# A change to a kernel

A Trainium2 kernel in raw Bass. Each change is traced through the code before it is run; then its result is given, and at the end why.

## The inputs

From the reference program:

~~~python
D_MODEL = 1024
BATCH = 1
SEQ = 256
DEPTH = 2
GRID_W = 64
CTX_LEN = 256
CHUNK = 128
Q_BLOCK = 128
ROPE_THETA = 10000.0
EPS = 1e-6
A_GROUPS = 4
A_GROUP_DIM = 128
A_WIDTH = A_GROUPS * A_GROUP_DIM
B_HEADS = 4
B_KV_HEADS = 2
B_HEAD_DIM = 128
B_Q_WIDTH = B_HEADS * B_HEAD_DIM
B_KV_WIDTH = B_KV_HEADS * B_HEAD_DIM
AB_IN_WIDTH = 2 * A_WIDTH + B_Q_WIDTH + 2 * B_KV_WIDTH
AB_OUT_WIDTH = A_WIDTH + B_Q_WIDTH
C_HEADS = 8
C_Q_RANK = 384
C_KV_RANK = 256
C_NOPE = 128
C_ROPE = 64
C_V = 128
D_FF = 2816
N_EXPERTS = 8
TOP_K = 2
D_FF_EXPERT = 3584
kernel_name = 'hybrid_gmlp_gqa_mla_moe_diffusion_trunk'
_drawn_inputs = setup_inputs
def setup_inputs(seed: int = 0) -> dict:
    key = jax.random.key(seed)
    keys = iter(jax.random.split(key, 40))
    f32 = jnp.float32
    def normal(shape, scale):
        return jax.random.normal(next(keys), shape, f32) * scale
    def gain(shape):
        return 1.0 + normal(shape, 0.02)
    ne = (DEPTH + 1) // 2
    no = DEPTH // 2
    return {
        'x': normal((BATCH, SEQ, D_MODEL), 1.0),
        'c': normal((BATCH, D_MODEL), 1.0),
        'ctx': normal((BATCH, CTX_LEN, D_MODEL), 1.0),
        'c_ctx': normal((D_MODEL,), 1.0),
        'ada_w': normal((DEPTH, D_MODEL, 6 * D_MODEL), 0.5 * D_MODEL ** -0.5),
        'ada_b': normal((DEPTH, 6 * D_MODEL), 0.02),
        'g_pre_mix': gain((DEPTH, D_MODEL)),
        'g_post_mix': gain((DEPTH, D_MODEL)),
        'g_pre_ffn': gain((DEPTH, D_MODEL)),
        'g_post_ffn': gain((DEPTH, D_MODEL)),
        'ab_w_in': normal((ne, D_MODEL, AB_IN_WIDTH), D_MODEL ** -0.5),
        'a_norm_g': gain((ne, A_WIDTH)),
        'a_ws': normal((ne, A_GROUPS, CHUNK, CHUNK), CHUNK ** -0.5),
        'a_bs': normal((ne, A_GROUPS, CHUNK), 0.02),
        'b_qnorm_g': gain((ne, B_HEAD_DIM)),
        'b_knorm_g': gain((ne, B_HEAD_DIM)),
        'ab_w_out': normal((ne, AB_OUT_WIDTH, D_MODEL), AB_OUT_WIDTH ** -0.5),
        'ffn_w_in': normal((ne, D_MODEL, 2 * D_FF), D_MODEL ** -0.5),
        'ffn_w_out': normal((ne, D_FF, D_MODEL), D_FF ** -0.5),
        'mla_w_dq': normal((no, D_MODEL, C_Q_RANK), D_MODEL ** -0.5),
        'mla_qnorm_g': gain((no, C_Q_RANK)),
        'mla_w_uq': normal((no, C_Q_RANK, C_HEADS * (C_NOPE + C_ROPE)), C_Q_RANK ** -0.5),
        'mla_w_dkv': normal((no, D_MODEL, C_KV_RANK + C_ROPE), D_MODEL ** -0.5),
        'mla_kvnorm_g': gain((no, C_KV_RANK)),
        'mla_w_ukv': normal((no, C_KV_RANK, C_HEADS * (C_NOPE + C_V)), C_KV_RANK ** -0.5),
        'mla_w_o': normal((no, C_HEADS * C_V, D_MODEL), (C_HEADS * C_V) ** -0.5),
        'moe_router': normal((no, D_MODEL, N_EXPERTS), D_MODEL ** -0.5),
        'moe_w_in': normal((no, N_EXPERTS, D_MODEL, 2 * D_FF_EXPERT), D_MODEL ** -0.5),
        'moe_w_out': normal((no, N_EXPERTS, D_FF_EXPERT, D_MODEL), D_FF_EXPERT ** -0.5),
    }
def setup_inputs(seed=0):
    import zlib
    import numpy as np
    out = dict(_drawn_inputs(seed))
    spreads = {}
    factors = {'g_pre_mix': 2.855,
     'g_post_mix': 2.866,
     'g_post_ffn': 5.996,
     'a_norm_g': 3.491,
     'a_bs': 3.044,
     'b_qnorm_g': 8.0,
     'b_knorm_g': 7.067,
     'mla_qnorm_g': 6.852,
     'mla_kvnorm_g': 3.679}
    for name, (base, spread) in spreads.items():
        noise = np.random.default_rng([zlib.crc32(name.encode()), seed]).standard_normal(out[name].shape)
        drawn = base * np.exp(spread * noise) if base else spread * noise
        out[name] = jnp.asarray(drawn.astype(out[name].dtype))
    for name, factor in factors.items():
        out[name] = (out[name] * factor).astype(out[name].dtype)
    return out
~~~

## The kernel

This version passes the check below. Parts that the changes do not touch are left out, as marked.

~~~python
from contextlib import ExitStack
import numpy as np
import concourse.bass as bass
from concourse import mybir
ALU = mybir.AluOpType
ACT = mybir.ActivationFunctionType
AXX = mybir.AxisListType.X
F32 = mybir.dt.float32
F32R = mybir.dt.float32r
BF16 = mybir.dt.bfloat16
I32 = mybir.dt.int32
U32 = mybir.dt.uint32
P = 128
D = 1024
KD = D // P
SEQ = 256
CTX = 256
NTOK = SEQ + CTX
NB = NTOK // P
LB = SEQ // P
GRID_W = 64
EPS = 1e-6
HD = 128
CROPE = 64
CQ, CKV = 384, 256
# ... lines 26 to 28 left out
UNIT = 2048
RAW = 6
SPL = 3
# ... lines 32 to 34 left out
N_ADA = 0
N_ABIN = N_ADA + 2 * 24
N_ABOUT = N_ABIN + 8
N_FIN = N_ABOUT + 4
N_FOUT = N_FIN + 22
N_MLA = N_FOUT + 11
N_MOE = N_MLA + 13
C_ID, C_TRI, C_IOTA = 0, 128, 256
C_CB, C_SB = 512, 768
C_CC, C_SC = 1024, 1152
C_SEL, C_BC, C_EPS, C_I8 = 1280, 1282, 1538, 1539
C_N = 1552
def constants():
# ... lines 48 to 52 left out
    row, col = (tok // GRID_W).astype(np.float32), (tok % GRID_W).astype(np.float32)
# ... lines 54 to 71 left out
def trunk(nc, x, c, ctx, c_ctx, ada_w, ada_b, g_pre_mix, g_post_mix, g_pre_ffn, g_post_ffn,
# ... lines 73 to 76 left out
    with es:
        def sb(name, shape, dt=F32):
            return es.enter_context(nc.sbuf_tensor(name, shape, dt))
        def sem(name):
            return es.enter_context(nc.semaphore(name))
        raw = [sb(f"raw{i}", [P, UNIT]) for i in range(RAW)]
        high = [sb(f"high{i}", [P, UNIT], F32R) for i in range(SPL)]
        low = [sb(f"low{i}", [P, UNIT], F32R) for i in range(SPL)]
        X = sb("X", [P, NB, D])
        ah = sb("ah", [P, KD * NTOK], F32R)
        al = sb("al", [P, KD * NTOK], F32R)
        tmp = sb("tmp", [P, 2 * 512])
        K = sb("K", [P, C_N])
        mixc = sb("mixc", [P, 1280])
        vec = sb("vec", [P, 64])
        modc = sb("modc", [P, 2, 2, 2, KD, 2])
        scol = sb("scol", [P, 2, 2, KD, 2])
        sc = sb("sc", [P, 160])
# ... lines 95 to 97 left out
        work = sb("work", [P, 11 * 1024])
        PS = es.enter_context(nc.psum_tensor("PS", [P, 8, 512], F32))
        gg_dram = nc.dram_tensor("gg_scratch", [6, P, D], F32).ap()
        ident = K[:, C_ID:C_ID + P]
        xn = work[:, 0:NB * D].rearrange("p (b d) -> p b d", b=NB)
        raw_loaded = [sem(f"raw_loaded{i}") for i in range(RAW)]
        high_made = sem("high_made")
        low_made = [sem(f"low_made{i}") for i in range(SPL)]
        unit_used = sem("unit_used")
        def load_unit(sp, n, src, it=0):
            if n >= RAW:
                m = makers(n)
                sp.wait_ge(low_made[n % SPL], m * ((n - RAW) // SPL + 1) + it * (2 * m))
            dst = raw[n % RAW][:, 0:src.shape[1] * src.shape[2]].rearrange("p (a n) -> p a n", a=src.shape[1])
            sp.dma_start(dst, src).then_inc(raw_loaded[n % RAW], 16)
        def split_high(act, n, it=0, width=UNIT):
            act.wait_ge(raw_loaded[n % RAW], 16 * (n // RAW + 1) + it * 16)
            if n >= SPL:
                act.wait_ge(unit_used, n - SPL + 1 + it * 6)
            act.activation(high[n % SPL][:, 0:width], raw[n % RAW][:, 0:width], ACT.Copy).then_inc(high_made, 1)
        def makers(n):
            return 2 if n % SPL == SPL - 1 else 1
        def split_low(eng, n, it, c0, c1):
            eng.wait_ge(high_made, n + 1 + it * 6)
            eng.tensor_tensor(low[n % SPL][:, c0:c1], raw[n % RAW][:, c0:c1],
                              high[n % SPL][:, c0:c1].bitcast(F32), ALU.subtract).then_inc(low_made[n % SPL], 1)
        def vector_low(dve, n, it=0, width=UNIT):
            split_low(dve, n, it, 0 if makers(n) == 1 else width // 2, width)
        def pool_low(pool, n, it=0, width=UNIT):
            split_low(pool, n, it, 0, width // 2)
        def unit_ready(pe, n, it=0):
            m = makers(n)
            pe.wait_ge(low_made[n % SPL], m * (n // SPL + 1) + it * (2 * m))
# ... lines 131 to 136 left out
        ahk = ah[:, :].rearrange("p (k t) -> p k t", k=KD)
        alk = al[:, :].rearrange("p (k t) -> p k t", k=KD)
# ... lines 139 to 161 left out
        hh = work[:, 6144:7168].rearrange("p (a n) -> p a n", a=2)
        yg = work[:, 7168:8192]
        SEL = work[:, 8192:8448].rearrange("p (b n) -> p b n", b=2)
        SELT = work[:, 8448:8704]
        RT = work[:, 8704:8768].rearrange("p (k n) -> p k n", k=KD)
        rs = work[:, 8768:9024]
        tab = work[:, 9024:9024 + 6 * (NE + 1)].rearrange("p (t b e) -> p t b e", t=3, b=LB)
        zero16 = work[:, 9216:9472].bitcast(BF16)
        anb, qgb, kgb = mixc[:, 0:512], mixc[:, 512:640], mixc[:, 640:768]
        wsT = mixc[:, 768:1280].rearrange("p (g i) -> p g i", g=4)
        XC = X[:, 2:4, :].rearrange("p b d -> p (b d)")
        sgf = tmp[:, :].rearrange("p (a n) -> p a n", a=2)
        fh = ah[:, 0:2048].rearrange("p (a t) -> p a t", a=4)
        fl = al[:, 0:2048].rearrange("p (a t) -> p a t", a=4)
        cqh, cql = (t[:, 0:768].rearrange("p (k t) -> p k t", k=3) for t in (ah, al))
        ckh, ckl = (t[:, 768:1792].rearrange("p (k t) -> p k t", k=2) for t in (ah, al))
        och, ocl = (t[:, 2048:4096].rearrange("p (k t) -> p k t", k=8) for t in (ah, al))
        xgh, xgl = (t[:, 0:1024].rearrange("p (k t) -> p k t", k=KD) for t in (ah, al))
        hth, htl = (t[:, 1024:2048].rearrange("p (a t) -> p a t", a=2) for t in (ah, al))
        s = {}
        for name in """consts_loaded pack_loaded x_loaded bias_loaded mixc_loaded gpost_loaded gg_loaded gg_stored0 gg_stored1
                rt_loaded out_stored
                pack_turned vec_ready silu_ready act_high act_ready rows_copied cols_done cols_ready
                gate_done gate_made ws_turned ws_ready dve_step
                gelu_made q_copied kv_copied gn_ms gn_root vn_ready mix_done gated cat_turned
                cat_high cat_low qk_turned qk_ready qn_ready kn_ready
                g_done u_done silu_made hid_made fd_high fd_ready
                c_copied c_turned c_scaled c_high c_ready kr_ready kr_turned kr_copied
                qr_done qr_copied qr_ready qr_turned qr_moved qn_done qn_moved kv_done kv_moved
# ... lines 191 to 222 stand in the diff
            dve.wait_ge(s["squared"], squares[2 * i] + nb)
            dve.tensor_scalar(sc[:, MS:MS + nb], sc[:, SS:SS + nb], 1.0 / D, EPS, ALU.mult, ALU.add).then_inc(s["mean_made"], 1)
# ... lines 225 to 269 stand in the diff
            dve.tensor_scalar(sc[:, MS:MS + nb], sc[:, SS:SS + nb], 1.0 / D, EPS, ALU.mult, ALU.add).then_inc(s["mean_made"], 1)
            dve.wait_ge(s["root_made"], 2 * i + 1 + 1)
# ... lines 272 to 281 stand in the diff
        PT = [[work[:, 6144:7168], work[:, 7168:8192]], [tmp[:, :], mixc[:, 0:1024]]]
        qrT = XC[:, 1024:2048].rearrange("p (h t) -> p h t", h=4)
        ATT = [dict(n=16, scale=HD ** -0.5), dict(n=16, scale=(HD + CROPE) ** -0.5)]
        MX, NBI, SUM, REC = 16, 32, 48, 64
        def att_keys(a, i):
            return (0, NTOK) if a == 1 or i < 8 else (SEQ, CTX)
        def att_pe(pe, a):
            m = att[a]
            n = ATT[a]["n"]
            def scores(i):
# ... lines 292 to 295 left out
                if a == 0:
                    h, t0 = (i // 2) % 4, (SEQ if i >= 8 else 0) + (i % 2) * P
# ... lines 298 to 303 left out
            def turn(i):
# ... lines 305 to 311 left out
                last.then_inc(m["turned"], 1)
            def values(h):
                k0, nk = att_keys(a, 2 * h)
                pe.wait_ge(m["pt"], 2 * h + 2)
                if h >= 2:
                    pe.wait_ge(m["low"], h - 1)
# ... lines 318 to 334 left out
        def att_act(act, a):
            m = att[a]
            n = ATT[a]["n"]
            def exp(i):
                nk = att_keys(a, i)[1]
                act.wait_ge(m["bias"], i + 1)
                if i >= 2:
                    act.wait_ge(m["turned"], i - 1)
                act.activation(PB[a][:, (i % 2) * 512:(i % 2) * 512 + nk], PS[:, i % 2, 0:nk], ACT.Exp,
                               bias=sc[:, NBI + i:NBI + i + 1], scale=ATT[a]["scale"],
                               accum_out=sc[:, SUM + i:SUM + i + 1]).then_inc(m["exp"], 1)
            def copy(i):
                nk = att_keys(a, i)[1]
                h = i // 2
                act.wait_ge(m["turned"], i + 1)
# ... lines 350 to 352 left out
                act.activation(pt[:, 0:nk // P, (i % 2) * P:(i % 2 + 1) * P],
                               PS[:, 2 + i % 2, 0:nk].rearrange("p (k q) -> p k q", q=P), ACT.Copy).then_inc(m["pt"], 1)
            def upper(h):
                act.wait_ge(m["o"], h + 1)
                act.activation(att_out(a, h, (ahk, och)), PS[:, 4 + h % 2, 0:256], ACT.Copy).then_inc(m["high"], 1)
# ... lines 358 to 364 left out
        def att_dve(dve, a, link):
            m = att[a]
            n = ATT[a]["n"]
            def peak(i):
# ... lines 369 to 371 left out
                dve.tensor_scalar(sc[:, NBI + i:NBI + i + 1], sc[:, MX + i:MX + i + 1], -ATT[a]["scale"], None,
                                  ALU.mult).then_inc(m["bias"], 1)
            def norm(i):
# ... lines 375 to 378 left out
                dve.tensor_scalar(p, p, sc[:, REC + i:REC + i + 1], None, ALU.mult).then_inc(m["p"], 1)
            def lower(h):
                dve.wait_ge(m["high"], h + 1)
                dve.tensor_tensor(att_out(a, h, (alk, ocl)), PS[:, 4 + h % 2, 0:256],
                                  att_out(a, h, (ahk, och)).bitcast(F32), ALU.subtract).then_inc(m["low"], 1)
# ... lines 384 to 398 left out
        MLA_W = [4 * CQ] * 2 + [4 * (CKV + CROPE)] * 2 + [1536] * 3 + [2048] * 2 + [2048] * 4
# ... lines 400 to 414 left out
        def _(sp):
            sp.dma_start(K[:, :], consts).then_inc(s["consts_loaded"], 16)
            pk = tmp[:, 0:P]
            for r, n, src in ((0, 8, c[0].rearrange("(k p) -> k p", p=P)), (8, 8, c_ctx.rearrange("(k p) -> k p", p=P)),
# ... lines 419 to 422 left out
                sp.dma_start(pk[r:r + n, :], src).then_inc(s["pack_loaded"], 16)
# ... lines 424 to 443 left out
            for j in range(9, 11):
                fin_pair(N_FIN + 2 * j, 0, j * 256)
            for j in range(11):
                load_unit(sp, N_FOUT + j, fout[:, 2 * j:2 * j + 2, :])
            for j in range(13):
                load_unit(sp, N_MLA + j, mla_src(j))
            def visit(v, e):
                wi, wo_ = rows_of(moe_w_in[0, e]), rows_of(moe_w_out[0, e])
                def up(n, it, col):
                    for j in range(4):
                        load_unit(sp, n + j, wi[:, 4 * (j % 2):4 * (j % 2) + 4, bass.ds(col + (j // 2) * D_FFE, FCH)], it)
                def down(n, it, blk):
                    for j in range(2):
                        load_unit(sp, n + j, wo_[:, bass.ds(blk + 2 * j, 2), :], it)
                up(U0, v * NCH, 0)
                with sp.Fori(0, 3) as i:
# ... lines 460 to 463 left out
            with sp.Fori(0, NE) as e:
                visit(e, e)
            sp.wait_ge(s["route_ready"], 1)
            with sp.Fori(0, NE) as e:
                n = sp.value_load(cnt[0:1, bass.ds(e, 1)], min_val=0, max_val=SEQ)
                with sp.If(n > P):
                    visit(e + NV, e)
                with sp.Else():
                    for j in range(6):
                        r = (N_MOE + j) % RAW
# ... lines 474 to 480 stand in the diff
        def _(pool):
            assert N_ADA == 0
            pool_low(pool, 2)
            pool_low(pool, 5)
# ... lines 485 to 499 stand in the diff
                    pool_low(pool, first, e * NCH + i)
                    pool_low(pool, first + 3, e * NCH + i)
            pool.wait_ge(s["route_ready"], 1)
            with pool.Fori(0, NE) as e:
                n = pool.value_load(cnt[0:1, bass.ds(e, 1)], min_val=0, max_val=SEQ)
                with pool.If(n > P):
                    with pool.Fori(0, NCH) as i:
                        pool_low(pool, first, (e + NV) * NCH + i)
                        pool_low(pool, first + 3, (e + NV) * NCH + i)
# ... lines 509 to 514 stand in the diff
                act.dma_start(X[:, 2 * b:2 * b + 2, :], src.rearrange("(b p) d -> p b d", p=P)).then_inc(s["x_loaded"], 16)
            for q in range(3):
                act.dma_start(modrows[32 * q + 4:32 * q + 5, :].rearrange("p (l a n) -> p l a n", l=2, n=512),
                              ada_b.rearrange("l (a q n) -> q l a n", q=3, n=512)[q:q + 1]).then_inc(s["bias_loaded"], 16)
            for j, g in enumerate((g_post_mix, g_post_ffn)):
                for l in range(2):
                    act.dma_start(gpost[:, 2 * j + l, :], g[l].partition_broadcast(P)).then_inc(s["gpost_loaded"], 16)
# ... lines 522 to 524 left out
            act.dma_start(work[:, 10240:10752].rearrange("p (g i) -> p g i", g=4),
# ... lines 526 to 529 left out
            act.activation(act4[:, :, 0:2], sil[:, :, :].rearrange("p s k -> p k s"), ACT.Copy).then_inc(s["act_high"], 1)
# ... lines 531 to 535 left out
            for n in range(N_ABIN, N_ABIN + 3):
# ... lines 537 to 541 left out
            for ch in range(4):
                for j in range(3 if ch == 0 else 2 * ch + 3, min(2 * ch + 5, 8)):
                    split_high(act, N_ABIN + j)
                act.wait_ge(unit_used, N_ABIN + 2 * ch + 2)
                for b in range(NB):
# ... lines 547 to 549 left out
                    else:
                        act.activation((Q, KV)[ch - 2][:, b, :], src, ACT.Copy).then_inc(s[("q_copied", "kv_copied")[ch - 2]], 1)
                if ch >= 2:
                    act.wait_ge(s["gn_ms"], ch - 1)
                    act.activation(sc[:, 96:112], sc[:, 96:112], ACT.Sqrt).then_inc(s["gn_root"], 1)
            for g in range(4):
                act.wait_ge(s["cat_turned"], g + 1)
                act.activation(ahk[:, g, :], PS[:, 2 + g % 2, :], ACT.Copy).then_inc(s["cat_high"], 1)
            for n in range(N_ABOUT, N_ABOUT + 3):
                split_high(act, n)
            for h in range(6):
                if h == 4:
                    act.wait_ge(s["gn_ms"], 3)
                    act.activation(sc[:, 96:104], sc[:, 96:104], ACT.Sqrt).then_inc(s["gn_root"], 1)
                act.wait_ge(s["qk_turned"], h + 1)
                act.activation(qT[:, h, :] if h < 4 else kT[:, h - 4, :], PS[:, 6 + h % 2, :], ACT.Copy).then_inc(s["qk_ready"], 1)
# ... lines 566 to 573 left out
            def ffn_silu(f0, it):
                if f0 % 2 == 0:
                    act.wait_ge(s["g_done"], f0 // 2 + 1 + it * 3)
                else:
                    act.wait_ge(unit_used, N_FIN + f0 + it * 6)
# ... lines 579 to 591 left out
            act.wait_ge(unit_used, N_FIN + 22)
            def hidden_high(f):
                act.wait_ge(s["hid_made"], f + 1)
                act.activation(fh[:, f % 4, :], HID[:, f, :], ACT.Copy).then_inc(s["fd_high"], 1)
# ... lines 596 to 608 left out
            act.wait_ge(unit_used, N_MLA + 2)
            for b in range(2):
                act.activation(cqn[:, b, :], PS[:, b, 0:CQ], ACT.Copy).then_inc(s["c_copied"], 1)
            act.wait_ge(unit_used, N_MLA + 4)
            for b in range(NB):
                act.activation(ckvn[:, b, :], PS[:, 2 + b, 0:CKV], ACT.Copy).then_inc(s["c_copied"], 1)
                act.activation(kr2[:, b, 0:CROPE], PS[:, 2 + b, CKV:CKV + CROPE], ACT.Copy).then_inc(s["c_copied"], 1)
# ... lines 616 to 618 left out
            act.activation(sc[:, 96:102], sc[:, 96:102], ACT.Sqrt).then_inc(s["gn_root"], 1)
            for k in range(5):
                act.wait_ge(s["c_scaled"], k + 1)
                dst = cqh[:, k, :] if k < 3 else ckh[:, k - 3, :]
                act.activation(dst, tmp[:, (k % 2) * 512:(k % 2) * 512 + (256 if k < 3 else 512)], ACT.Copy).then_inc(s["c_high"], 1)
            act.wait_ge(s["kr_turned"], 1)
            act.activation(krT, PS[:, 7, :], ACT.Copy).then_inc(s["kr_copied"], 1)
            for b in range(2):
                act.wait_ge(s["qr_done"], b + 1)
                act.activation(qrt[:, b, :], PS[:, b, :], ACT.Copy).then_inc(s["qr_copied"], 1)
            for h in range(8):
                act.wait_ge(*((s["qn_done"], h + 1) if h < 7 else (unit_used, N_MLA + 7)))
                act.activation(qnT[:, h, :], PS[:, 2 + h % 4, 0:256], ACT.Copy).then_inc(s["qn_moved"], 1)
            for n in range(N_MLA + 7, N_MLA + 9):
                split_high(act, n, 0, MLA_W[n - N_MLA])
            for p in range(4):
                act.wait_ge(s["qr_turned"], p + 1)
                act.activation(qrT[:, p, :], PS[:, 6 + p % 2, 0:256], ACT.Copy).then_inc(s["qr_moved"], 1)
            for j in range(16):
                act.wait_ge(*((s["kv_done"], j + 1) if j < 15 else (unit_used, N_MLA + 9)))
                dst = knT[:, j, :] if j < 8 else V1[:, (j - 8) // 2, ((j - 8) % 2) * 512:((j - 8) % 2 + 1) * 512]
                act.activation(dst, PS[:, j % 6, :], ACT.Copy).then_inc(s["kv_moved"], 1)
            for n in range(N_MLA + 9, N_MLA + 12):
                split_high(act, n)
            att_act(act, 1)
            act.wait_ge(att[1]["o"], 8)
            act.dma_start(GGm, gg_dram[4]).then_inc(s["gg_loaded"], 16)
            split_high(act, N_MLA + 12)
# ... lines 647 to 653 stand in the diff
            def tokens(g, hf):
                act.wait_ge(s["xg_scaled"], g * 2 + hf + 1)
                act.activation(xgh[:, 4 * hf:4 * hf + 4, :].rearrange("p k t -> p (k t)"),
                               tmp[:, hf * 512:(hf + 1) * 512], ACT.Copy).then_inc(s["xg_high"], 1)
            def visit(v, chained):
                split_high(act, U0 + 3, v * NCH)
                silu(U0 + 2, v * NCH, 0)
                def body(n, it, par):
                    for j in range(3):
                        split_high(act, n + j, it)
                    turned(it + (n - UC) // 6 + 1, 1 - par)
# ... lines 665 to 676 left out
                turned(v * NCH + NCH, 0)
# ... lines 678 to 683 left out
            def turned(count, par):
                act.wait_ge(s["ht_done"], count)
                act.activation(hth[:, par, :], PS[:, 4, :], ACT.Copy).then_inc(s["ht_high"], 1)
# ... lines 687 to 696 left out
            with act.Fori(0, NE) as e:
                n = act.value_load(cnt[0:1, bass.ds(e, 1)], min_val=0, max_val=SEQ)
# ... lines 699 to 705 left out
                with act.Else():
                    act.wait_ge(high_made, N_MOE + v * VISIT)
# ... lines 708 to 711 left out
            res_act(act, 3, lambda b: ACC[:, b, :], (s["acc_made"], 2 * NE + 2))
        @block.vector
        def _(dve):
            class Link:
                n = 0
                def __call__(self, ins):
# ... lines 718 to 727 stand in the diff
            dve.tensor_copy(vec[:, 0:57], PS[:, 7, 0:57]).then_inc(s["vec_ready"], 1)
            dve.wait_ge(s["act_high"], 1)
            dve.tensor_tensor(act4[:, :, 2:4], sil[:, :, :].rearrange("p s k -> p k s"),
                              act4[:, :, 0:2].bitcast(F32), ALU.subtract).then_inc(s["act_ready"], 1)
            def ada_chunk(q, units, col):
                dve.wait_ge(unit_used, units)
                dve.tensor_copy(modrows[32 * q:32 * q + 4, bass.ds(col, 512)], PS[0:4, q, :]).then_inc(s["rows_copied"], 1)
# ... lines 735 to 744 left out
            for l in range(2):
                for w in range(2):
                    for t in range(2):
                        for kh in range(2):
                            o = 2 * (((l * 2 + w) * 2 + t) * KD + 4 * kh)
                            last = dve.tensor_copy(modc[:, l, w, t, 4 * kh:4 * kh + 4, :].rearrange("p k s -> p (k s)"),
                                                   PS[:, 5 + row(l, 3 * w + t, 4 * kh)[0], o:o + 8])
            last.then_inc(s["cols_ready"], 1)
            dve.wait_ge(s["cols_ready"], 1)
            for l in range(2):
                for w in range(2):
                    g = vec[:, 16 + 16 * w + 8 * l:24 + 16 * w + 8 * l].unsqueeze(2).broadcast_to([P, KD, 2])
# ... lines 757 to 760 left out
            last.then_inc(s["cols_ready"], 1)
            dve.wait_ge(s["gpost_loaded"], 64)
            for i in range(6):
# ... lines 764 to 767 left out
                dve.tensor_tensor(ggmake[:, i % 2, :], ps_rows(i % 2), gpost[:, gp, :], ALU.mult).then_inc(s["gate_made"], 1)
# ... lines 769 to 787 left out
            def mean_squares(v, groups):
# ... lines 789 to 792 left out
                dve.tensor_scalar(sc[:, 96:96 + groups], sc[:, 96:96 + groups], 1.0 / P, EPS, ALU.mult, ALU.add).then_inc(s["gn_ms"], 1)
# ... lines 794 to 803 left out
            dve.tensor_tensor(V, V, anb.unsqueeze(1).broadcast_to([P, NB, 512]), ALU.mult).then_inc(s["vn_ready"], 1)
            dve.wait_ge(s["q_copied"], NB)
# ... lines 806 to 824 left out
            for g in range(4):
                dve.wait_ge(s["cat_high"], g + 1)
                dve.tensor_tensor(alk[:, g, :], PS[:, 2 + g % 2, :], ahk[:, g, :].bitcast(F32), ALU.subtract).then_inc(s["cat_low"], 1)
            dve.wait_ge(s["kv_copied"], NB)
# ... lines 829 to 834 left out
            dve.tensor_scalar(sc[:, 96:104], sc[:, 96:104], 1.0 / P, EPS, ALU.mult, ALU.add).then_inc(s["gn_ms"], 1)
# ... lines 836 to 856 left out
            def ffn_hidden(f0, f, it):
# ... lines 858 to 860 left out
                else:
                    dve.wait_ge(unit_used, N_FIN + f0 + 1 + it * 6)
                dve.tensor_tensor(HID[:, bass.ds(f, 1), :].rearrange("p a t -> p (a t)"), sgf[:, f0 % 2, :],
                                  PS[:, 2 * (f0 % 2) + 1, :], ALU.mult).then_inc(s["hid_made"], 1)
# ... lines 865 to 874 left out
            def hidden_low(f):
                dve.wait_ge(s["fd_high"], f + 1)
                dve.tensor_tensor(fl[:, f % 4, :], HID[:, f, :], fh[:, f % 4, :].bitcast(F32), ALU.subtract).then_inc(s["fd_ready"], 1)
# ... lines 878 to 893 left out
            dve.tensor_scalar(sc[:, 98:102], sc[:, 98:102], 1.0 / CKV, EPS, ALU.mult, ALU.add).then_inc(s["gn_ms"], 1)
# ... lines 895 to 909 left out
            def c_lower(k):
# ... lines 911 to 913 left out
                dve.tensor_tensor(d, tmp[:, (k % 2) * 512:(k % 2) * 512 + w], u.bitcast(F32), ALU.subtract).then_inc(s["c_ready"], 1)
            for k in range(5):
# ... lines 916 to 919 left out
                dve.tensor_scalar(tmp[:, (k % 2) * 512:(k % 2) * 512 + w], PS[:, 6 + k % 2, 0:w], vec[:, 48 + k:49 + k], None,
                                  ALU.mult).then_inc(s["c_scaled"], 1)
# ... lines 922 to 976 left out
            def hidden(count, n, it, par):
                dve.wait_ge(s["esilu_made"], count)
                dve.wait_ge(unit_used, n + it * 6)
                dve.tensor_tensor(hh[:, par, :], sg[:, par, :], PS[:, 2 * par + 1, :], ALU.mult).then_inc(s["h_made"], 1)
            def turned(count, par):
                dve.wait_ge(s["ht_high"], count)
                dve.tensor_tensor(htl[:, par, :], PS[:, 4, :], hth[:, par, :].bitcast(F32), ALU.subtract).then_inc(s["ht_ready"], 1)
# ... lines 984 to 989 left out
            def scaled(g, hf):
# ... lines 991 to 995 left out
            def tokens(g, hf):
                dve.wait_ge(s["xg_high"], g * 2 + hf + 1)
                dve.tensor_tensor(xgl[:, 4 * hf:4 * hf + 4, :].rearrange("p k t -> p (k t)"), tmp[:, hf * 512:(hf + 1) * 512],
                                  xgh[:, 4 * hf:4 * hf + 4, :].rearrange("p k t -> p (k t)").bitcast(F32),
                                  ALU.subtract).then_inc(s["xg_ready"], 1)
            def accumulate(w):
                dve.wait_ge(s["scattered"], w + 2)
                dve.wait_ge(s["acc_made"], w + 2)
                dve.tensor_tensor(ACC.rearrange("p b n -> p (b n)"), ACC.rearrange("p b n -> p (b n)"),
                                  PS[:, 2:6, :].rearrange("p a n -> p (a n)"), ALU.add).then_inc(s["acc_made"], 1)
            def visit(v, e, chained):
# ... lines 1007 to 1034 left out
                dve.wait_ge(unit_used, N_MOE + VISIT + v * VISIT)
                dve.wait_ge(s["selt_copied"], v + 1)
                dve.tensor_scalar(yg, PS[:, 6:8, :].rearrange("p a n -> p (a n)"), gslot, None, ALU.mult).then_inc(s["y_gated"], 1)
# ... lines 1038 to 1074 left out
        def _(pe):
            pe.wait_ge(s["consts_loaded"], 16)
            pe.wait_ge(s["pack_loaded"], 16 * 7)
            pe.transpose(PS[:, 7, 0:57], tmp[0:57, 0:P], K[0:57, C_ID:C_ID + 57]).then_inc(s["pack_turned"], 1)
# ... lines 1079 to 1097 left out
            for l in range(2):
                for w in range(2):
                    for t in range(2):
                        for k in range(KD):
                            q, col = row(l, 3 * w + t, k)
                            o = 2 * (((l * 2 + w) * 2 + t) * KD + k)
                            last = pe.matmul(PS[:, 5 + q, o:o + 2], modrows[32 * q:32 * q + 5, col:col + P],
                                             K[32 * q:32 * q + 5, C_SEL:C_SEL + 2], start=True, stop=True)
            last.then_inc(s["cols_done"], 1)
            for i, (l, part, st) in enumerate(((0, 2, 0), (0, 2, 1), (0, 5, 0), (0, 5, 1), (1, 2, 0), (1, 5, 0))):
                if i >= 2:
                    pe.wait_ge(s["gate_made"], i - 1)
                for hf in range(2):
                    q, col = row(l, part, 4 * hf)
                    last = pe.matmul(PS[:, 2 * (i % 2) + hf, :], K[32 * q:32 * q + 5, C_BC + st * P:C_BC + (st + 1) * P],
                                     modrows[32 * q:32 * q + 5, col:col + 512], start=True, stop=True)
                last.then_inc(s["gate_done"], 1)
            pe.wait_ge(s["mixc_loaded"], 64)
            pe.wait_ge(s["cols_ready"], 1)
            for g in range(4):
                last = pe.transpose(PS[:, 6, g * P:(g + 1) * P], work[:, 10240 + g * P:10240 + (g + 1) * P], ident)
            last.then_inc(s["ws_turned"], 1)
# ... lines 1120 to 1126 stand in the diff
                    unit_ready(pe, u)
                    wh, wl = halves(u, 4)
                    for b in range(NB):
                        if kh == 0 and ch >= 2:
                            pe.wait_ge(s["gelu_made"], (ch - 2) * NB + b + 1)
                        for k in range(4):
                            kk = 4 * kh + k
                            last = product(pe, PS[:, (ch % 2) * 4 + b, :], ahk[:, kk, b * P:(b + 1) * P],
                                           alk[:, kk, b * P:(b + 1) * P], wh[:, k, :], wl[:, k, :],
                                           kk == 0, kk == KD - 1)
                    last.then_inc(unit_used, 1)
            pe.wait_ge(s["vn_ready"], 1)
            pe.wait_ge(s["q_copied"], NB)
            for b in range(NB):
# ... lines 1141 to 1146 left out
            pe.wait_ge(s["gated"], NB)
            for g in range(4):
                if g >= 2:
                    pe.wait_ge(s["cat_low"], g - 1)
                for b in range(NB):
                    last = pe.transpose(PS[:, 2 + g % 2, b * P:(b + 1) * P], U[:, b, g * P:(g + 1) * P], ident)
                last.then_inc(s["cat_turned"], 1)
            pe.wait_ge(s["qn_ready"], 1)
            pe.wait_ge(s["kv_copied"], NB)
            for h in range(6):
# ... lines 1157 to 1160 left out
                for b in range(NB):
                    t = Q[:, b, h * P:(h + 1) * P] if h < 4 else KV[:, b, (h - 4) * P:(h - 3) * P]
                    last = pe.transpose(PS[:, 6 + h % 2, b * P:(b + 1) * P], t, ident)
# ... lines 1164 to 1167 left out
            pe.wait_ge(att[0]["low"], 8)
            for j in range(4):
                u = N_ABOUT + j
                unit_ready(pe, u)
                wh, wl = halves(u, 2)
                for b in range(NB):
                    for k in range(2):
                        kk = 2 * j + k
                        for hf in range(2):
# ... lines 1177 to 1185 stand in the diff
                    for gu in range(2):
                        if j == 0:
                            unit_ready(pe, n + gu, it)
                        if gu == 0 and f >= 2:
                            pe.wait_ge(s["hid_made"], f - 1 + it * 6)
                        wh, wl = (t[:, :, j * P:(j + 1) * P] for t in halves(n + gu, KD))
                        for k in range(KD):
                            last = product(pe, PS[:, 2 * (f % 2) + gu, :], wh[:, k, :], wl[:, k, :], ahk[:, k, :], alk[:, k, :],
                                           k == 0, k == KD - 1)
                        last.then_inc(s[("g_done", "u_done")[gu]] if j == 0 else unit_used, 1)
            for j in range(3):
                ffn_pair(2 * j, N_FIN + 2 * j, 0)
            with pe.Fori(0, 2) as i:
                for j in range(3):
                    ffn_pair(6 + 2 * j, N_FIN + 6 + 2 * j, i)
            for j in range(9, 11):
                ffn_pair(2 * j, N_FIN + 2 * j, 0)
            pe.wait_ge(s["hid_made"], 22)
            for d in range(11):
                u = N_FOUT + d
                unit_ready(pe, u)
                wh, wl = halves(u, 2)
                for k in range(2):
                    f = 2 * d + k
                    pe.wait_ge(s["fd_ready"], f + 1)
                    for b in range(NB):
                        for hf in range(2):
# ... lines 1213 to 1221 stand in the diff
                wh, wl = halves(u, 4, MLA_W[j])
                w = CQ if j < 2 else CKV + CROPE
                for b in range(LB if j < 2 else NB):
                    for k in range(4):
                        kk = 4 * (j % 2) + k
                        last = product(pe, PS[:, b if j < 2 else 2 + b, 0:w], ahk[:, kk, b * P:(b + 1) * P],
                                       alk[:, kk, b * P:(b + 1) * P], wh[:, k, :], wl[:, k, :], kk == 0, kk == KD - 1)
# ... lines 1229 to 1231 left out
            for k in range(5):
                if k >= 2:
                    pe.wait_ge(s["c_scaled"], k - 1)
                for b in range(LB if k < 3 else NB):
                    t = cqn[:, b, k * P:(k + 1) * P] if k < 3 else ckvn[:, b, (k - 3) * P:(k - 2) * P]
                    last = pe.transpose(PS[:, 6 + k % 2, b * P:(b + 1) * P], t, ident)
                last.then_inc(s["c_turned"], 1)
            pe.wait_ge(s["c_scaled"], 4)
            for b in range(NB):
                last = pe.transpose(PS[:, 7, b * P:(b + 1) * P], kr2[:, b, :], ident)
            last.then_inc(s["kr_turned"], 1)
            for j in range(3):
                unit_ready(pe, N_MLA + 4 + j)
            pe.wait_ge(s["c_ready"], 3)
            uq = [[t.rearrange("p a (h d) -> p (a h) d", h=8) for t in halves(N_MLA + 4 + k, 1, 1536)] for k in range(3)]
            for b in range(LB):
# ... lines 1248 to 1261 left out
            pe.wait_ge(s["qr_ready"], LB)
# ... lines 1263 to 1272 left out
            ukv = [[t.rearrange("p a (h d) -> p (a h) d", h=8) for t in halves(N_MLA + 7 + k, 1)] for k in range(2)]
# ... lines 1274 to 1290 left out
            pe.wait_ge(att[1]["low"], 8)
            for j in range(4):
                u = N_MLA + 9 + j
                unit_ready(pe, u)
                wh, wl = halves(u, 2)
                for b in range(LB):
                    for k in range(2):
                        kk = 2 * j + k
                        for hf in range(2):
# ... lines 1300 to 1308 stand in the diff
                    for t in (ahk, alk):
                        last = pe.matmul(PS[:, 0, 8 * b:8 * b + 8], t[:, k, b * P:(b + 1) * P].bitcast(F32), RT[:, k, :],
                                         start=(k == 0 and t is ahk), stop=(k == KD - 1 and t is alk))
            last.then_inc(s["logits_done"], 1)
            pe.wait_ge(s["mask_made"], 1)
            mk = [tab[:, 1, b, 0:NE] for b in range(LB)]
            ones = rs[:, 64:192]
            tri = K[:, C_TRI:C_TRI + P]
# ... lines 1317 to 1322 left out
            def turn(count, par):
                pe.wait_ge(s["h_made"], count)
                for j in range(4):
                    last = pe.transpose(PS[:, 4, j * P:(j + 1) * P], hh[:, par, j * P:(j + 1) * P], ident)
# ... lines 1327 to 1399 left out
            with pe.Fori(0, NE) as e:
# ... lines 1401 to 1405 left out
                with pe.Else():
                    pe.wait_ge(unit_used, N_MOE + v * VISIT)
# ... lines 1408 to 1428 left out
~~~

## The check

Each version is built for the chip and then run in the instruction-level simulator with its race detector on. The run must end, and the outputs must be finite and agree with the reference within bounds. A version can fail by a data race, a semaphore race, a deadlock, NaN or inf, wrong values, a read of memory that it has not written, or a refusal by the build. The simulator fills memory that was never written with NaN and refuses most reads of bytes that still belong to an earlier tile.

## Change 1, to the kernel above

~~~diff
--- before.py
+++ after.py
@@ -191,32 +191,67 @@
                 logits_done route1 route_exp mask_made pos_done route_ready
                 sel_made gathered selt_done xg_scaled xg_high xg_ready selt_copied
                 esilu_made h_made ht_done ht_high ht_ready y_gated scattered acc_made
-                resid_done squared mean_made root_made""".split():
+                resid_done resid_pool y_scaled y_done squared mean_made root_made""".split():
             s[name] = sem(name)
         PRE = [(NB, 0, 0), (NB, 0, 1), (NB, 1, 0), (LB, 1, 1)]
-        pre = [{n: sem(f"pre{i}_{n}") for n in "xn turned scaled high low".split()} for i in range(4)]
+        pre = [{n: sem(f"pre{i}_{n}") for n in "xn turned scaled act_scaled high low pool_low".split()} for i in range(4)]
         RES = [(NB, 0), (NB, 2), (LB, 4), (LB, 5)]
         squares = [0]
         for i in range(4):
             squares += [squares[-1] + PRE[i][0], squares[-1] + PRE[i][0] + RES[i][0]]
         att = [{n: sem(f"att{i}_{n}") for n in "scored bias exp p turned pt o high low".split()} for i in range(2)]
         SS, MS, RSTD = 0, 4, 8
+        junk = ah[:, 3072:4096]
+        SCR = [tmp[:, 0:512], tmp[:, 512:1024], work[:, 6144:6656], work[:, 6656:7168]]
+        OLD = [0, 2, 4, 5]
+        RDONE = [0, 2, 4, 5]
+        YDONE = [0, 3, 6]
+        def x_ready(eng, i, b):
+            eng.wait_ge(s["resid_done" if b % 2 else "resid_pool"], OLD[i - 1] + b // 2 + 1)
+        def act_warm(act, col):
+            act.activation(sc[:, col:col + 1], K[:, C_EPS:C_EPS + 1], ACT.Sqrt)
         def pre_act(act, i):
+            nb, layer, place = PRE[i]
+            m = pre[i]
+            if i == 0:
+                act_warm(act, 155)
+                act.wait_ge(s["x_loaded"], 32)
+            for b in range(nb):
+                if i:
+                    x_ready(act, i, b)
+                if b:
+                    act.wait_ge(s["squared"], squares[2 * i] + b)
+                act.activation(junk, X[:, b, :], ACT.Square, accum_out=sc[:, SS + b:SS + b + 1]).then_inc(s["squared"], 1)
+            act.wait_ge(s["mean_made"], 2 * i + 1)
+            act.activation(sc[:, MS:MS + nb], sc[:, MS:MS + nb], ACT.Sqrt).then_inc(s["root_made"], 1)
+            def upper(k):
+                act.wait_ge(m["scaled"], k + 1)
+                if nb > LB:
+                    act.wait_ge(m["act_scaled"], k + 1)
+                act.activation(ahk[:, k, 0:nb * P], SCR[k % 4][:, 0:nb * P], ACT.Copy).then_inc(m["high"], 1)
+            if i == 0:
+                act.wait_ge(s["cols_ready"], 2)
+            for k in range(KD):
+                if nb > LB:
+                    act.wait_ge(m["turned"], k + 1)
+                    if k >= 4:
+                        low_ready(act, i, k - 4)
+                    act.activation(SCR[k % 4][:, SEQ:], PS[:, 4 + k % 4, 0:SEQ], ACT.Identity,
+                                   bias=modc[:, layer, place, 0, k, 1:2], scale=scol[:, layer, place, k, 1:2]).then_inc(m["act_scaled"], 1)
+                if k:
+                    upper(k - 1)
+            upper(KD - 1)
+        def low_ready(eng, i, k):
+            eng.wait_ge(pre[i]["pool_low" if k % 2 else "low"], k // 2 + 1)
+        def pre_low(eng, i, k):
             nb = PRE[i][0]
             m = pre[i]
-            if i == 0:
-                act.wait_ge(s["x_loaded"], 32)
-            else:
-                act.wait_ge(s["resid_done"], [0, 4, 8, 10][i])
-            for b in range(nb):
-                if b:
-                    act.wait_ge(s["squared"], squares[2 * i] + b)
-                act.activation(tmp[:, :], X[:, b, :], ACT.Square, accum_out=sc[:, SS + b:SS + b + 1]).then_inc(s["squared"], 1)
-            act.wait_ge(s["mean_made"], 2 * i + 1)
-            act.activation(sc[:, MS:MS + nb], sc[:, MS:MS + nb], ACT.Sqrt).then_inc(s["root_made"], 1)
-            for k in range(KD):
-                act.wait_ge(m["scaled"], k + 1)
-                act.activation(ahk[:, k, 0:nb * P], tmp[:, (k % 2) * 512:(k % 2) * 512 + nb * P], ACT.Copy).then_inc(m["high"], 1)
+            eng.wait_ge(m["high"], k + 1)
+            eng.tensor_tensor(alk[:, k, 0:nb * P], SCR[k % 4][:, 0:nb * P],
+                              ahk[:, k, 0:nb * P].bitcast(F32), ALU.subtract).then_inc(m["pool_low" if k % 2 else "low"], 1)
+        def pre_pool(pool, i):
+            for k in range(1, KD, 2):
+                pre_low(pool, i, k)
         def pre_dve(dve, i, link):
             nb, layer, place = PRE[i]
             m = pre[i]
@@ -225,45 +260,52 @@
             dve.wait_ge(s["root_made"], 2 * i + 1)
             link(dve.reciprocal(sc[:, RSTD:RSTD + nb], sc[:, MS:MS + nb]))
             for b in range(nb):
+                if i:
+                    x_ready(dve, i, b)
                 dve.tensor_scalar(xn[:, b, :], X[:, b, :], sc[:, RSTD + b:RSTD + b + 1], None, ALU.mult).then_inc(m["xn"], 1)
-            def lower(k):
-                dve.wait_ge(m["high"], k + 1)
-                dve.tensor_tensor(alk[:, k, 0:nb * P], tmp[:, (k % 2) * 512:(k % 2) * 512 + nb * P],
-                                  ahk[:, k, 0:nb * P].bitcast(F32), ALU.subtract).then_inc(m["low"], 1)
             if i == 0:
                 dve.wait_ge(s["cols_ready"], 2)
             for k in range(KD):
                 dve.wait_ge(m["turned"], k + 1)
-                if k >= 2:
-                    dve.wait_ge(m["low"], k - 1)
-                for st in range(nb // LB):
-                    last = dve.tensor_scalar(tmp[:, (k % 2) * 512 + st * SEQ:(k % 2) * 512 + (st + 1) * SEQ],
-                                             PS[:, k % 2, st * SEQ:(st + 1) * SEQ],
-                                             scol[:, layer, place, k, st:st + 1], modc[:, layer, place, 0, k, st:st + 1],
-                                             ALU.mult, ALU.add)
-                last.then_inc(m["scaled"], 1)
-                if k:
-                    lower(k - 1)
-            lower(KD - 1)
+                if k >= 4:
+                    low_ready(dve, i, k - 4)
+                dve.tensor_scalar(SCR[k % 4][:, 0:SEQ], PS[:, k % 4, 0:SEQ], scol[:, layer, place, k, 0:1],
+                                  modc[:, layer, place, 0, k, 0:1], ALU.mult, ALU.add).then_inc(m["scaled"], 1)
+                if k % 2:
+                    pre_low(dve, i, k - 1)
         def pre_pe(pe, i):
             nb = PRE[i][0]
             m = pre[i]
             pe.wait_ge(m["xn"], nb)
             for k in range(KD):
-                if k >= 2:
-                    pe.wait_ge(m["scaled"], k - 1)
+                if k >= 4:
+                    pe.wait_ge(m["scaled"], k - 3)
+                    if nb > LB:
+                        pe.wait_ge(m["act_scaled"], k - 3)
                 for b in range(nb):
-                    last = pe.transpose(PS[:, k % 2, b * P:(b + 1) * P], xn[:, b, k * P:(k + 1) * P], ident)
+                    last = pe.transpose(PS[:, 4 * (b // LB) + k % 4, (b % LB) * P:(b % LB + 1) * P], xn[:, b, k * P:(k + 1) * P], ident)
                 last.then_inc(m["turned"], 1)
+        def pre_done(pe, i):
+            for k in (KD - 2, KD - 1):
+                low_ready(pe, i, k)
         def res_act(act, i, y, done):
             nb = RES[i][0]
-            act.wait_ge(*done)
+            act_warm(act, 156 + i)
             for b in range(nb):
+                if i == 3 or b == nb - 1:
+                    act.wait_ge(*done)
+                else:
+                    act.wait_ge(s["y_done"], YDONE[i] + b + 1)
                 if b:
                     act.wait_ge(s["squared"], squares[2 * i + 1] + b)
                 act.activation(tmp[:, :], y(b), ACT.Square, accum_out=sc[:, SS + b:SS + b + 1]).then_inc(s["squared"], 1)
             act.wait_ge(s["mean_made"], 2 * i + 1 + 1)
             act.activation(sc[:, MS:MS + nb], sc[:, MS:MS + nb], ACT.Sqrt).then_inc(s["root_made"], 1)
+        YG = [tmp[:, :], work[:, 6144:7168]]
+        def res_pool(pool, i):
+            for b in range(0, RES[i][0], 2):
+                pool.wait_ge(s["y_scaled"], RDONE[i] + b // 2 + 1)
+                pool.tensor_tensor(X[:, b, :], X[:, b, :], YG[0], ALU.add).then_inc(s["resid_pool"], 1)
         def res_dve(dve, i, y, gate, link):
             nb = RES[i][0]
             dve.wait_ge(s["squared"], squares[2 * i + 1] + nb)
@@ -272,10 +314,16 @@
             link(dve.reciprocal(sc[:, RSTD:RSTD + nb], sc[:, MS:MS + nb]))
             dve.wait_ge(s["gg_loaded"], 16 * (i + 1))
             for b in range(nb):
-                link(dve.scalar_tensor_tensor(out=tmp[:, :], in0=y(b), scalar=sc[:, RSTD + b:RSTD + b + 1],
-                                              in1=gate(b), op0=ALU.mult, op1=ALU.mult))
-                dve.tensor_tensor(X[:, b, :], X[:, b, :], tmp[:, :], ALU.add).then_inc(s["resid_done"], 1)
-                link.after_resid()
+                if b >= 2 and b % 2 == 0:
+                    dve.wait_ge(s["resid_pool"], RDONE[i] + b // 2)
+                ins = dve.scalar_tensor_tensor(out=YG[b % 2], in0=y(b), scalar=sc[:, RSTD + b:RSTD + b + 1],
+                                               in1=gate(b), op0=ALU.mult, op1=ALU.mult)
+                if b % 2 == 0:
+                    ins.then_inc(s["y_scaled"], 1)
+                else:
+                    link(ins)
+                    dve.tensor_tensor(X[:, b, :], X[:, b, :], YG[1], ALU.add).then_inc(s["resid_done"], 1)
+                    dve.wait_ge(s["resid_done"], RDONE[i] + b // 2 + 1)
         def ps_rows(b):
             return PS[:, 2 * b:2 * b + 2, :].rearrange("p a n -> p (a n)")
         PB = [work[:, 4096:5120], XC[:, 0:1024]]
@@ -474,7 +522,7 @@
                         sp.wait_ge(raw_loaded[r], 16 * ((N_MOE + j) // RAW) + (e + NV) * (16 * NCH))
                         sp.sem_inc(raw_loaded[r], 16 * NCH)
             for b in range(LB):
-                sp.wait_ge(s["resid_done"], 11 + b)
+                sp.wait_ge(s["resid_done" if b % 2 else "resid_pool"], 6)
                 sp.dma_start(out[0, b * P:(b + 1) * P, :], X[:, b, :]).then_inc(s["out_stored"], 16)
             sp.wait_ge(s["out_stored"], 16 * LB)
         @block.gpsimd
@@ -485,15 +533,27 @@
             with pool.Fori(0, 7) as i:
                 pool_low(pool, 8, i)
                 pool_low(pool, 11, i)
-            for n in range(N_ABIN, N_FIN):
+            def unit(n):
                 if n % SPL == SPL - 1:
-                    pool_low(pool, n)
+                    pool_low(pool, n, 0, MLA_W[n - N_MLA] if N_MLA <= n < N_MOE else UNIT)
+            for n in range(N_ABIN, N_ABIN + 3):
+                unit(n)
+            pre_pool(pool, 0)
+            for n in range(N_ABIN + 3, N_FIN + 3):
+                unit(n)
+            res_pool(pool, 0)
+            pre_pool(pool, 1)
             with pool.Fori(0, 3) as i:
-                pool_low(pool, N_FIN + 2, i)
                 pool_low(pool, N_FIN + 5, i)
-            for n in range(N_FIN + 18, N_MOE):
-                if n % SPL == SPL - 1:
-                    pool_low(pool, n, 0, MLA_W[n - N_MLA] if n >= N_MLA else UNIT)
+                pool_low(pool, N_FIN + 8, i)
+            for n in range(N_FIN + 21, N_MLA + 3):
+                unit(n)
+            res_pool(pool, 1)
+            pre_pool(pool, 2)
+            for n in range(N_MLA + 3, N_MOE):
+                unit(n)
+            res_pool(pool, 2)
+            pre_pool(pool, 3)
             first = next(n for n in range(N_MOE, N_MOE + 3) if n % SPL == SPL - 1)
             with pool.Fori(0, NE) as e:
                 with pool.Fori(0, NCH) as i:
@@ -509,6 +569,7 @@
                 with pool.Else():
                     pool.wait_ge(low_made[SPL - 1], 2 * (first // SPL) + (e + NV) * (4 * NCH))
                     pool.sem_inc(low_made[SPL - 1], 2 * NCH)
+            res_pool(pool, 3)
         @block.scalar
         def _(act):
             for b, src in enumerate((x[0], ctx[0])):
@@ -647,7 +708,7 @@
             res_act(act, 2, ps_rows, (unit_used, N_MLA + 13))
             act.dma_start(RT, moe_router[0].rearrange("(k p) e -> p k e", p=P)).then_inc(s["rt_loaded"], 16)
             pre_act(act, 3)
-            act.wait_ge(s["resid_done"], 10)
+            act.wait_ge(s["resid_done"], 5)
             act.dma_start(GGm, gg_dram[5]).then_inc(s["gg_loaded"], 16)
             act.wait_ge(s["route1"], 1)
             act.activation(rs[:, 32:34], rs[:, 32:34], ACT.Exp).then_inc(s["route_exp"], 1)
@@ -718,10 +779,6 @@
                     ins.then_inc(s["dve_step"], 1)
                     self.n += 1
                     dve.wait_ge(s["dve_step"], self.n)
-                resid = 0
-                def after_resid(self):
-                    self.resid += 1
-                    dve.wait_ge(s["resid_done"], self.resid)
             link = Link()
             dve.wait_ge(s["pack_turned"], 1)
             dve.wait_ge(s["silu_ready"], 1)
@@ -1120,7 +1177,7 @@
             pe.wait_ge(s["gate_made"], 6)
             pre_pe(pe, 0)
             pe.wait_ge(s["ws_ready"], 1)
-            pe.wait_ge(pre[0]["low"], KD)
+            pre_done(pe, 0)
             for ch in range(4):
                 for kh in range(2):
                     u = N_ABIN + 2 * ch + kh
@@ -1177,9 +1234,11 @@
                             last = product(pe, PS[:, 2 * b + hf, :], ahk[:, kk, b * P:(b + 1) * P], alk[:, kk, b * P:(b + 1) * P],
                                            wh[:, k, hf * 512:(hf + 1) * 512], wl[:, k, hf * 512:(hf + 1) * 512],
                                            kk == 0, kk == KD - 1)
+                    if j == 3 and b < NB - 1:
+                        last.then_inc(s["y_done"], 1)
                 last.then_inc(unit_used, 1)
             pre_pe(pe, 1)
-            pe.wait_ge(pre[1]["low"], KD)
+            pre_done(pe, 1)
             def ffn_pair(f0, n, it):
                 for j in range(2):
                     f = f0 + j
@@ -1213,9 +1272,11 @@
                             last = product(pe, PS[:, 2 * b + hf, :], fh[:, f % 4, b * P:(b + 1) * P], fl[:, f % 4, b * P:(b + 1) * P],
                                            wh[:, k, hf * 512:(hf + 1) * 512], wl[:, k, hf * 512:(hf + 1) * 512],
                                            f == 0, f == 21)
+                        if f == 21 and b < NB - 1:
+                            last.then_inc(s["y_done"], 1)
                 last.then_inc(unit_used, 1)
             pre_pe(pe, 2)
-            pe.wait_ge(pre[2]["low"], KD)
+            pre_done(pe, 2)
             for j in range(4):
                 u = N_MLA + j
                 unit_ready(pe, u)
@@ -1300,9 +1361,11 @@
                             last = product(pe, PS[:, 2 * b + hf, :], och[:, kk, b * P:(b + 1) * P], ocl[:, kk, b * P:(b + 1) * P],
                                            wh[:, k, hf * 512:(hf + 1) * 512], wl[:, k, hf * 512:(hf + 1) * 512],
                                            kk == 0, kk == KD - 1)
+                    if j == 3 and b < LB - 1:
+                        last.then_inc(s["y_done"], 1)
                 last.then_inc(unit_used, 1)
             pre_pe(pe, 3)
-            pe.wait_ge(pre[3]["low"], KD)
+            pre_done(pe, 3)
             pe.wait_ge(s["rt_loaded"], 16)
             for b in range(LB):
                 for k in range(KD):
~~~

### Trace

1. Hunks in order.
- Semaphores: `resid_pool`, `y_scaled`, `y_done`, and per pre-norm `act_scaled`, `pool_low`.
- `pre_act`: squares go to `junk = ah[:, 3072:4096]`. ACT scales the upper token half from banks 4-7 and rounds into `ahk`.
- `pre_dve`: DVE scales tokens 0:256 from banks 0-3 and makes even lows. Pool makes odd lows through `pre_pool`.
- `SCR`: four slots, tmp 0:512, tmp 512:1024, work 6144:6656, work 6656:7168.
- `pre_pe`: banks `4 * (b // LB) + k % 4`. `pre_done` replaces the wait on low 8.
- `res_act`: warm Sqrt into sc 156+i, early squares on `y_done`.
- `res_dve`/`res_pool`: odd blocks added by DVE, even by Pool; `YG` is tmp and work 6144:7168.
- SP: output waits of 6. Pool program regrouped around the norms.
- ACT: gate reload waits `resid_done` 5. `after_resid` is removed. PE gains three `y_done` increments.

2. Residual counts. DVE increments `resid_done` 2, 2, 1, 1 (totals 2, 4, 5, 6); Pool increments `resid_pool` alike. `x_ready` with `OLD[i-1]`: i=1 waits 1,1,2,2; i=2 waits 3,3,4,4; i=3 waits 5,5. SP waits 6 on each. `y_scaled` goes to 6 and Pool waits 1,2 / 3,4 / 5 / 6. All match, with one incrementing engine each.

3. Can YG[0] be overwritten under Pool? At b=2 DVE waits `resid_pool` at `RDONE[i] + 1`, the add of b=0. YG[1] at b=3 follows `dve.wait_ge(s["resid_done"], RDONE[i] + 1)`. `link(ins)` separates the YG[1] write from its read, as a same-engine read needs on VectorE. The removed `after_resid` wait is replaced there for odd blocks and by `x_ready` for even ones.

4. `y_done`: 3 + 3 + 1 increments. ACT waits 1..3, 4..6, 7 from `YDONE`; the last block uses `done`. In ab_out each increment is on the final matmul of block b at j=3; in FFN-out it is at f=21. PE then writes banks 2b+2 onward while ACT reads 2b, 2b+1. The banks are disjoint, and matmuls complete in program order, so those that ACT reads are finished. The last matmul carries only `unit_used`, since b < NB-1 guards the other.

5. Pre-norm loop, nb=4. k=0: PE turns into banks 0 and 4. DVE scales SCR[0][0:256]; ACT writes SCR[0][256:512]. k=1: DVE scales, then `pre_low(0)` waits high 1; ACT does its k=1 half, then `upper(0)`, which needs scaled 1 and act_scaled 1. No cycle. k=4: PE waits scaled 1 and act_scaled 1; both scalers wait low 1. k=5: both wait pool_low 1, and Pool needs high 2, given by ACT at k=2. k=7: DVE's `pre_low(6)` needs high 7, given by ACT's `upper(6)` after its k=7 scale. `upper(7)` then frees Pool's last. Low and pool_low each end at 4, and `pre_done` waits 4 on both.

6. nb=2 (i=3): ACT runs only `upper`, PE waits only scaled, and banks stay 0-3. It proceeds without act_scaled.

7. Do ACT and DVE collide in a PSUM bank? DVE reads k%4, ACT reads 4+k%4. Never the same bank. In its new work Pool's operands are SCR, `ahk`, `alk`, X and tmp, all SBUF, so the PSUM ban on GpSimd is respected.

8. `junk` is `ahk` k=6,7. For i=1, 2, 3 the write waits `resid_pool`, which follows the last PE read through `unit_used` and `squared`. For i=0 only `x_loaded` stands before it in `pre_act`. `act4` and `modrows` are defined in unprinted lines, so overlap cannot be tested. Squares are ordered by `squared`, and later `upper` writes come after ACT's wait on `mean_made`, which follows `squared`.

9. SCR against YG on entering pre 1: ACT and DVE have passed `x_ready` for every b, so Pool's last read of tmp and DVE's read of work 6144:7168 are over. HID presumably covers work; its first writes come after `pre_done(pe, 1)`, so Pool's last read is closed.

10. Does YG[1] overlap `GGm`? The gate loaded from `gg_dram[5]` lives through the MoE, where `hh = work[:, 6144:7168]` is written, so it sits elsewhere. The gates of residuals 0 and 1 and `ggmake` have unprinted placements.

11. Gate reload after `resid_done` 5: the b=1 read precedes it on DVE. The b=0 read precedes `y_scaled` 5 and `resid_pool` 5, which ACT met in `pre_act(act, 3)`.

12. Pool units. N_ABIN=48, N_FIN=60, N_FOUT=82, N_MLA=93, N_MOE=106. Printed order gives 50; 53,56,59,62; the Fori gives 65,68,71,74,77,80; then 83,86,89,92,95; then 98,101,104. Every n%3==2 occurs once. Pool takes 62 before `res_pool(0)`, and 95 before `res_pool(1)`, so ACT must split them before its matching `pre_act`; those ACT lines are left out. Unit 104 is split at `range(N_MLA + 9, N_MLA + 12)`, before `res_act(act, 2`. Unit 50 is split before the ABIN channel work.

13. sc columns 155..159 fit in 160. C_EPS comes with `consts_loaded`, which ACT reaches transitively if it waits on `pack_turned`; that wait is not printed.

14. New banks at i=0. PE transposes the spatial weights into `PS[:, 6, ...]` with `ws_turned`, then waits gate_made 6 and runs `pre_pe(pe, 0)`; `ws_ready` is waited only afterwards. At k=2, b=2 PE now writes bank 6. Is the evacuation of bank 6 over? `pre_pe` waits `m["xn"]` = 4, which follows DVE's work and ACT's `root_made` 1. If either engine copies bank 6 before its pre-norm, that wait closes it; if after, the copy reads what `pre_pe` wrote there, and the values are wrong. The copy is in unprinted lines on either engine, so it stays open. Banks 5-7 of the column products were read before `cols_ready`, which PE has waited.

15. Weighing. All printed counts, slots and banks agree, and no cycle appears. The riskiest new access is the bank 6 transpose at i=0, closed by `pe.wait_ge(m["xn"], nb)` provided the copy precedes the pre-norm in its engine's program; next are `junk` at i=0 and Pool's place for unit 62. The forecast is a pass, with wrong values from bank 6 as the main alternative.

Verdict before the run: it passes the check (chance of passing: 64 in 100).

### Result

The version passed the check.

## Why change 1 passed

A near version failed with a data race:

~~~text
PsumBankConflict: PSUM bank conflict (core 0): Activation READ(PS) and the earlier DVE READ(PS) both use PSUM bank 0, partitions 0-31, and nothing orders them: the earlier instruction is DVE instruction #111 and engine Activation is only synchronized with DVE instructions through #110.
[cut]
~~~

From that version to this one:

~~~diff
--- before.py
+++ after.py
@@ -237,5 +237,5 @@
                     if k >= 4:
                         low_ready(act, i, k - 4)
-                    act.activation(SCR[k % 4][:, SEQ:], PS[:, k, SEQ:], ACT.Identity,
+                    act.activation(SCR[k % 4][:, SEQ:], PS[:, 4 + k % 4, 0:SEQ], ACT.Identity,
                                    bias=modc[:, layer, place, 0, k, 1:2], scale=scol[:, layer, place, k, 1:2]).then_inc(m["act_scaled"], 1)
                 if k:
@@ -270,5 +270,5 @@
                 if k >= 4:
                     low_ready(dve, i, k - 4)
-                dve.tensor_scalar(SCR[k % 4][:, 0:SEQ], PS[:, k, 0:SEQ], scol[:, layer, place, k, 0:1],
+                dve.tensor_scalar(SCR[k % 4][:, 0:SEQ], PS[:, k % 4, 0:SEQ], scol[:, layer, place, k, 0:1],
                                   modc[:, layer, place, 0, k, 0:1], ALU.mult, ALU.add).then_inc(m["scaled"], 1)
                 if k % 2:
@@ -279,6 +279,10 @@
             pe.wait_ge(m["xn"], nb)
             for k in range(KD):
+                if k >= 4:
+                    pe.wait_ge(m["scaled"], k - 3)
+                    if nb > LB:
+                        pe.wait_ge(m["act_scaled"], k - 3)
                 for b in range(nb):
-                    last = pe.transpose(PS[:, k, b * P:(b + 1) * P], xn[:, b, k * P:(k + 1) * P], ident)
+                    last = pe.transpose(PS[:, 4 * (b // LB) + k % 4, (b % LB) * P:(b % LB + 1) * P], xn[:, b, k * P:(k + 1) * P], ident)
                 last.then_inc(m["turned"], 1)
         def pre_done(pe, i):
@@ -295,5 +299,5 @@
                 if b:
                     act.wait_ge(s["squared"], squares[2 * i + 1] + b)
-                act.activation(junk, y(b), ACT.Square, accum_out=sc[:, SS + b:SS + b + 1]).then_inc(s["squared"], 1)
+                act.activation(tmp[:, :], y(b), ACT.Square, accum_out=sc[:, SS + b:SS + b + 1]).then_inc(s["squared"], 1)
             act.wait_ge(s["mean_made"], 2 * i + 1 + 1)
             act.activation(sc[:, MS:MS + nb], sc[:, MS:MS + nb], ACT.Sqrt).then_inc(s["root_made"], 1)
~~~

In the norms with `nb > LB`, the upper and lower token halves of each 128-row slice `k` are now scaled by two engines at once. Both wait for `turned` (and from `k = 4` on for `low_ready`), and neither waits for the other's scaling of the same slice before reading PSUM. What keeps them legal is placement. PE transposes into `PS[:, 4 * (b // LB) + k % 4, ...]`, so DVE reads banks 0-3 through `PS[:, k % 4, 0:SEQ]` and ACT reads banks 4-7 through `PS[:, 4 + k % 4, 0:SEQ]`.

The near version kept all four token blocks of slice `k` in bank `k`: DVE read `PS[:, k, 0:SEQ]` and ACT read `PS[:, k, SEQ:]`. The columns are disjoint, but the bank is shared. The message names two reads of bank 0, partitions 0-31, with ACT synchronized only through DVE #110; the pair is likely the two scalings at `k = 0`.

The rule comes from the message and agrees with the Trainium skill on PSUM: two engines may not be in one bank and quadrant at once, reads included, whatever the columns.

The split leaves four slots per half, so slices 4 to 7 reuse banks. `pe.wait_ge(m["scaled"], k - 3)` and, for `nb > LB`, `pe.wait_ge(m["act_scaled"], k - 3)` hold that reuse: at `k = 4` both need 1, the reads of slice 0. Dropping these waits alone is not run.

On a chip. No chip run of this version is shown, and a pass in the simulator leaves that open.

The trace in hindsight. The forecast was right. Step 7 decided it: DVE stays in banks 0-3 and ACT in 4-7, "Never the same bank"; step 5 closes the bank reuse at k=4. The recount agrees: `resid_done` and `resid_pool` end at 6, `y_done` at 7, low and `pool_low` at 4 per norm, and Pool's units are each taken once. Step 15 ranked bank 6 at i=0 above the shared-bank hazard that the near version really hit. Steps 8, 10, 12, 13 and 14 rested on left-out lines, and step 9 on a guess ("presumably"). The pass settles in the simulator the doubts on `junk` at i=0, unit 62's place and bank 6, not which line closes each.

To carry over. When a PSUM read formerly done by one engine is divided between ACT and DVE and nothing orders the two parts, check that their parts lie in different banks (or quadrants), not merely different columns, and that the writer waits for both readers before a bank is reused.
